# A change to a kernel

A Trainium2 kernel in raw Bass. Each change is traced through the code before it is run; then its result is given, and at the end why.

## The inputs

From the reference program:

~~~python
D_MODEL = 1024
BATCH = 1
SEQ = 128
DEPTH = 2
DEC_BATCH = 1
DEC_SEQ = 512
PAST_LEN = 128
GRID_W = 64
F_GROUPS = 4
F_GROUP_DIM = 64
F_WIDTH = F_GROUPS * F_GROUP_DIM
MLA_HEADS = 8
QK_NOPE = 64
QK_ROPE = 32
V_DIM = 64
Q_LORA = 256
KV_LORA = 128
MLA_WIDTH = MLA_HEADS * V_DIM
GLA_HEADS = 4
GLA_DK = 32
GLA_DV = 64
GLA_WIDTH = GLA_HEADS * GLA_DV
GLA_GATE_RANK = 16
GLA_TAU = 16.0
GLA_CHUNK = 64
D_FF = 4 * D_MODEL
N_BRANCH = 3
ROPE_BASE = 10000.0
NORM_EPS = 1e-6
Q_BLOCK = 128
IN_SIZES = (F_WIDTH, Q_LORA, KV_LORA, QK_ROPE, GLA_HEADS * GLA_DK, GLA_HEADS * GLA_DK,
            GLA_WIDTH, GLA_WIDTH, GLA_GATE_RANK, GLA_GATE_RANK, N_BRANCH * D_MODEL)
D_IN = F_WIDTH + Q_LORA + KV_LORA + QK_ROPE + 2 * GLA_HEADS * GLA_DK + 2 * GLA_WIDTH + 2 * GLA_GATE_RANK + N_BRANCH * D_MODEL
kernel_name = 'hybrid_fourier_mla_gla_prefix_dit_step'
~~~

The reference program's inputs, by name, type and shape:

~~~text
x_prompt: float32 [1, 128, 1024]
x_sample: float32 [1, 512, 1024]
c: float32 [1, 1024]
cache_mla_ckv: float32 [1, 2, 128, 128]
cache_mla_krope: float32 [1, 2, 128, 32]
state_gla: float32 [1, 2, 2, 4, 32, 64]
c_ctx: float32 [1024]
w_mod: float32 [2, 1024, 6144]
b_mod: float32 [2, 6144]
norm1_g: float32 [2, 1024]
w_in: float32 [2, 1024, 4544]
mla_q_norm_g: float32 [2, 256]
mla_kv_norm_g: float32 [2, 128]
w_q_up: float32 [2, 256, 768]
w_kv_up: float32 [2, 128, 1024]
gla_wa2_f: float32 [2, 16, 128]
gla_ba_f: float32 [2, 128]
gla_wa2_b: float32 [2, 16, 128]
gla_ba_b: float32 [2, 128]
gla_norm_g: float32 [2, 256]
w_o_fourier: float32 [2, 256, 1024]
w_o_mla: float32 [2, 512, 1024]
w_o_gla: float32 [2, 256, 1024]
w_out: float32 [2, 1024, 1024]
norm2_g: float32 [2, 1024]
w_ff1: float32 [2, 1024, 4096]
w_ff2: float32 [2, 4096, 1024]
final_norm_g: float32 [1024]
~~~

## The kernel

This version passes the check below. Parts that the changes do not touch are left out, as marked.

~~~python
from contextlib import ExitStack
import numpy as np
import concourse.bass as bass
from concourse import mybir
ALU = mybir.AluOpType
ACT = mybir.ActivationFunctionType
AX = mybir.AxisListType
F32 = mybir.dt.float32
F32R = mybir.dt.float32r
U8 = mybir.dt.uint8
P = 128
D = 1024
KT = D // P
DEPTH = 2
CTX = 128
LAT = 512
TOK = CTX + LAT
HALF = TOK // 2
GRID_W = 64
EPS = 1e-6
F_W = 256
FREQ = LAT // 2 + 1
Q_LORA = 256
KV_LORA = 128
HEADS = 8
NOPE = 64
ROPE = 32
V_DIM = 64
KEYS = TOK + CTX
QK = NOPE + ROPE
ATT_SCALE = float(QK) ** -0.5
G_HEADS = 4
G_DK = 32
G_DV = 64
CH = 128
NCH = TOK // CH
LEVELS = [64, 32, 16, 8, 4, 2, 1, 0]
TAU = 16.0
PER = 12 + 4 * KT + KT + 4 * 2 * KT
GATE0 = 12
MIX0 = GATE0 + KT
OUT0 = MIX0 + 3 * KT
FF0 = OUT0 + KT
FRONT_TILES, OUT_TILES, FF_BLOCKS = 12, KT, 4
MAIN = DEPTH * PER
RAW = 4
SPLIT = 2
NORM_LAG = (2, 2)
MIX_LAG = 4
HALVES = (1, 0)
PAIRS = FRONT_TILES + 5 * KT + OUT_TILES + FF_BLOCKS * 2 * KT
O_MIX = FRONT_TILES
O_OUT = O_MIX + 5 * KT
O_FF = O_OUT + OUT_TILES
GATE_GLUE, GATE_BLOCK, GATE_PREP, GATE_LEVEL = (5, 5, 6), (1, 1, 2, 2, 2), (8, 8), 11
G_PREP = sum(GATE_GLUE)
G_LEVELS = G_PREP + sum(GATE_BLOCK) + sum(GATE_PREP)
GATE_LAST = 7
G_LAST = 2 * KT * KT - GATE_LAST
assert G_LEVELS + 8 * GATE_LEVEL == 2 * KT * KT
UNITS = 6 * DEPTH
UNIT_PAIRS = KT // 2
MOD_PAIRS = UNITS * UNIT_PAIRS
START_PAIRS = 2 * UNIT_PAIRS
FIRST_PAIRS = START_PAIRS
def mods_after(s):
    l, i = divmod(s, PER)
    if MIX0 <= i < OUT0:
        m, q = divmod(i - MIX0, 3)
        return int(q == 0 or q == 2 and m in (3, 7))
    if OUT0 < i <= OUT0 + (4 if l == 0 else 2):
        return 1
    if l == 0 and i - FF0 in (1, 2):
        return 1
    if l == 0 and FF0 + KT < i < FF0 + 48:
        return int((i - FF0) % 16 in (9, 10, 12, 13))
    return 0
MOD_FROM = [START_PAIRS + sum(mods_after(t) for t in range(s)) for s in range(MAIN + 1)]
assert MOD_FROM[MAIN] == MOD_PAIRS
def stream_order():
    order = [("main", 0), ("main", 1)]
    for s in range(MAIN):
        if s + 2 < MAIN:
            order.append(("main", s + 2))
        order += [("mod", n) for n in range(2 * MOD_FROM[s], 2 * MOD_FROM[s + 1])]
    return order
ORDER = stream_order()
PLACE = {tile: t for t, tile in enumerate(ORDER)}
def unit_ends(s):
    if not 0 <= s < MAIN:
        return []
    return [n // UNIT_PAIRS for n in range(MOD_FROM[s], MOD_FROM[s + 1]) if n % UNIT_PAIRS == UNIT_PAIRS - 1]
SEVEN = 7
def first_seven(l, f):
    return 0 if f > 0 else 4 if l == 0 else 6
def by_sevens(s):
    i = s % PER
    if MIX0 <= i < OUT0:
        m, q = divmod(i - MIX0, 3)
        return m >= 1 and q < 2
    f, q = divmod(i - FF0, 2 * KT)
    return f >= 0 and q in range(first_seven(s // PER, f), KT)
def leads(s):
    i = s % PER
    return by_sevens(s) and ((i - MIX0) % 3 == 0 if i < OUT0 else (i - FF0) % 2 == 0)
def in_mix(s):
    return MIX0 <= s % PER < OUT0
def plain(s):
    return sum(not by_sevens(t) for t in range(s + 1))
def ring_entries():
    out = []
    for s in range(MAIN):
        if leads(s):
            out += [(s, n, False) for n in range(SEVEN)]
        elif not by_sevens(s):
            out += [(s, n, True) for n in range(2)]
    return out
def behind_norm(s):
    return s % PER in (FF0, FF0 + 1) or s in (0, PER, PER + 1)
ENTRIES = ring_entries()
IN_RING = [r for r, (s, n, whole) in enumerate(ENTRIES) if not behind_norm(s)]
RING_AT = {r: c for c, r in enumerate(IN_RING)}
RING = {s: r for r, (s, n, whole) in enumerate(ENTRIES) if n == 0}
LEADERS = [s for s in range(MAIN) if leads(s)]
BLOCK = {s: SEVEN * n for n, s in enumerate(LEADERS)}
PLAIN = [plain(s) for s in range(MAIN)]
def whole_product(o, l):
    if O_MIX <= o < O_OUT:
        m, q = divmod(o - O_MIX, 5)
        return m == 0 or q >= 2
    return o < O_FF or not by_sevens(l * PER + FF0 + o - O_FF)
def done(o, l=0):
    return sum(whole_product(n, l) for n in range(o + 1)) + (KT if o >= O_MIX else 0)
def blocks_until(s):
    return BLOCK[s] + 6 if leads(s) else BLOCK[s - 1] + 7
DONE = done(PAIRS - 1)
def product_of(s, half):
    l, i = divmod(s, PER)
    if i < MIX0:
        n = i + 1
    elif i < OUT0:
        m, q = divmod(i - MIX0, 3)
        n = done(O_MIX + 5 * m + (q if q < 2 else 3 + half))
    else:
        n = done(O_OUT + (i - OUT0), l)
    return l * DONE + n
def query_block(u):
    return (u + 1) % 5
def halves_in(lo, up):
    return range(lo // KT, up // KT)
SM_WQ = 0
SM_WK = SM_WQ + 2 * HEADS * P
SM_WV = SM_WK + HEADS * NOPE
SM_WA = SM_WV + HEADS * V_DIM
SM_CKV = SM_WA + 2 * P
SM_KR = SM_CKV + CTX
SM_ST = SM_KR + CTX
SM_N = SM_ST + 2 * G_HEADS * G_DV
V_BMOD = 0
V_N1 = V_BMOD + 6 * KT
V_N2 = V_N1 + KT
V_QG = V_N2 + KT
V_KVG = V_QG + 2
V_BA = V_KVG + 1
V_GG = V_BA + 2
V_N = V_GG + 2
C_ONE = 0
C_SEL = C_ONE + P
C_ID = C_SEL + 4
C_O128 = C_ID + P
C_B64 = C_O128 + P
C_DC = C_B64 + P
C_DS = C_DC + P
C_XC = C_DS + P
C_XS = C_XC + P
C_COS = C_XS + P
C_BM = C_COS + LAT
C_N = C_BM + G_HEADS * G_DV
U_DFT = 0
U_NEG = U_DFT + 2 * 4 * FREQ
U_ZFTOK = U_DFT + 2 * 4 * LAT
U_PQ = U_ZFTOK + NCH * F_W
U_ZFT = U_PQ + 4 * TOK
U_V = 0
U_KN = U_V + 6 * HEADS * V_DIM
U_KR = U_KN + 2 * KEYS
U_QN = U_KR + KEYS
U_QR = U_QN + 2 * TOK
U_P = U_QR + TOK
U_RT = U_P + 3 * TOK
U_E = 0
U_QK = U_E + 2 * 2 * TOK
U_T = U_QK + 2 * 2 * TOK
U_KT = U_T + G_HEADS * TOK
U_QD = U_KT + 8 * P
U_N = 2 * KT * TOK
BLOCKS = 5 * HEADS // 2
V_BANK = (4, 5, 4, 5, 0, 1)
FIRST_BANK = (3, 0, 1, 2, 3)
U_BANK = (0, 1, 2, 3)
assert U_RT + 2 * LAT <= U_N and U_QD + 2 * TOK <= U_N and U_ZFT + 2 * TOK <= U_N
LN = "natural_log"
EXP = "exp_and_others"
class Engine:
    def __init__(self, eng, per_layer, step=None):
        self.eng, self.per_layer, self.step = eng, per_layer, step
        self.n, self.layer = 0, 0
    def at(self, sem, n, layer=None):
        per, start = self.per_layer[id(sem)]
        return (self.layer if layer is None else layer) * per + n + start
    def link(self, ins):
        self.n += 1
        ins.then_inc(self.step, 1)
        self.eng.wait_ge(self.step, self.n)
def build(nc, xT, cond, first, stream, small, vecs, table, dft, mask, yT, ckvT_out, krT_out, st_out, x_kept):
    per_layer = {}
    at = [-(-nc.sbuf_base // 32) * 32]
    def sb(name, shape, dt=F32, size=4):
        t = nc.alloc_sbuf_tensor_at(name, shape, dt, offset=at[0])
        at[0] += -(-int(np.prod(shape[1:])) * size // 32) * 32
        return t
    with ExitStack() as ctx:
        x = sb("x", [P, KT, TOK])
        H = nc.alloc_sbuf_tensor_at("h_scratch", [P, 2 * KT * TOK], F32, offset=at[0])
        hh = sb("h_hi_parts", [P, KT, TOK], F32R)
        hl = sb("h_lo_parts", [P, KT, TOK], F32R)
        U = nc.alloc_sbuf_tensor_at("scratch", [P, U_N], F32, offset=at[0])
# ... lines 228 to 230 left out
        M = sb("merged", [P, KT, TOK])
# ... lines 232 to 239 left out
        cst = sb("tables", [P, C_N])
        msk = sb("level_masks", [P, len(LEVELS), P], U8, 1)
        cnd = sb("cond_raw", [P, KT, 2])
        csf = sb("cond_sigmoid", [P, KT, 2])
        cs = sb("cond_silu_columns", [P, KT, 32])
        modv = sb("modulation", [P, 6 * KT, 2])
        aff = sb("norm_scales", [P, 2, KT, 2])
        zero_eps = sb("zero_and_eps", [P, 2])
# ... lines 248 to 251 left out
        FB = sb("gate_prefix_sums", [P, 2, NCH, CH + 1])
# ... lines 253 to 262 left out
        assert at[0] <= nc.sbuf_usable_end, at[0] - nc.sbuf_usable_end
        ps = ctx.enter_context(nc.psum_tensor("ps", [P, 8, 512], F32))
        def sem(name, per=0, start=0):
            s = ctx.enter_context(nc.semaphore(name))
            per_layer[id(s)] = (per, start)
            return s
        raw_in = [sem(f"raw_in{j}") for j in range(RAW)]
        w_hi = sem("w_hi")
        w_ready = sem("w_ready")
        mm_done = sem("mm_done", DONE)
        pair_free = [sem(f"pair_free{j}", PAIRS // 2) for j in range(2)]
        mod_mm = sem("mod_mm")
        mod_row = sem("mod_row")
        mod_turned = sem("mod_turned")
        mod_read = sem("mod_read")
        x_squared = sem("x_squared", 2 * (KT - 2), KT)
        half_mm = sem("half_mm", 4)
        half_added = sem("half_added", 4)
        half_squared = sem("half_squared", 8)
        sums = sem("sums", 4, 1)
        meansq = sem("meansq", 4, 1)
        rstd = sem("rstd", 4, 1)
        first_hat = sem("first_hat")
        xhat = sem("xhat", 4 * KT, -KT // 2)
        h_hi = sem("h_hi", 4 * KT)
        h_ready = sem("h_ready", 4 * KT)
        lora_sq = sem("lora_sq", 1)
        zf_turned = sem("zf_turned", 1)
        gv_turned = sem("gv_turned", 1)
        zf_tok_ready = sem("zf_tok_ready", 1)
        gv_tok_ready = sem("gv_tok_ready", 1)
        lora_ms = sem("lora_ms", 1)
        lora_rstd = sem("lora_rstd", 1)
        lora_ready = sem("lora_ready", 1)
        la_mm = sem("la_mm", 1)
        la_u_ready = sem("la_u_ready", 2)
        la_log = sem("la_log", 2)
        prefix_ready = sem("prefix_ready", 1)
        dft_mm = sem("dft_mm", 4)
        f_cols = sem("f_cols", 1)
        r_sig = sem("r_sig", 2)
        gate_mm = sem("gate_mm", 2 * KT)
        gate_sb = sem("gate_sb", 2 * KT)
        gate_used = sem("gate_used", KT)
        x_back = [sem(f"x_back{k}", 16) for k in range(KT)]
        x_out = [sem(f"x_out{k}") for k in range(KT)]
        pq_act = sem("pq_act", 1)
        pq_dve = sem("pq_dve", 1)
        f_mm = sem("f_mm", 1)
# ... lines 312 to 376 left out
        dve_step = sem("dve_step")
# ... lines 378 to 393 left out
        G = lat[:, 0:3 * TOK].rearrange("p (b n) -> p b n", b=3)
# ... lines 395 to 400 left out
        DFT = U[:, U_DFT:U_DFT + 8 * FREQ].rearrange("p (a t n) -> p a t n", a=2, t=4)
        neg_sin = U[:, U_NEG:U_NEG + P]
        PQ = U[:, U_PQ:U_PQ + 4 * TOK].rearrange("p (a n) -> p a n", a=4)
# ... lines 404 to 412 left out
        E = U[:, U_E:U_E + 4 * TOK].rearrange("p (b a n) -> p b a n", b=2, a=2)
# ... lines 414 to 416 left out
        QD = U[:, U_QD:U_QD + 2 * TOK].rearrange("p (d n) -> p d n", d=2)
        KD = x[:, 3:5, :]
        OT = gqk
        OSQ = FB[:, :, :, :].rearrange("p d c n -> p (d c n)")[:, 0:2 * TOK].rearrange("p (t n) -> p t n", t=2)
        OR = lat[:, 0:2 * TOK].rearrange("p (t n) -> p t n", t=2)
# ... lines 422 to 427 left out
        def tab(c, n=P, rows=slice(0, P)):
            return cst[rows, c:c + n]
        def vl(l, c, n=1):
            return vec[:, l * V_N + c:l * V_N + c + n]
        def halves(ap):
            return ap.rearrange("p (h n) -> p h n", h=2)
        def pair(o):
            return ps[:, 2 * (o % 2):2 * (o % 2) + 2, 0:HALF]
        def groups(o):
            p = pair(o)
            return ((0, p[:, 0, 0:CTX], slice(0, CTX)), (1, p[:, 0, CTX:HALF], slice(CTX, HALF)),
                    (1, p[:, 1, :], slice(HALF, TOK)))
        def first_space(n):
            if n < 10:
                return U[:, n * D:(n + 1) * D]
            return H[:, (n - 10) * D:(n - 9) * D]
        def half_cols(h):
            return slice(h * HALF, (h + 1) * HALF)
        def half_groups(h):
            return ((0, slice(0, CTX)), (1, slice(CTX, HALF))) if h == 0 else ((1, slice(HALF, TOK)),)
        def copies(s):
            return pair_sb[in_mix(s)]
        def mrow(u):
            return mod_row_sb[in_mix(MOD_FROM.index((u + 1) * UNIT_PAIRS) - 1 if u > 1 else 0)]
        def quarter(t, r, c):
            return t[:, 4 * r:4 * r + 4, half_cols(c)]
        QUARTER = ((0, 0), (0, 1), (1, 1), (1, 0))
        def diff(mix, n):
            if mix:
                return mix_full_a[:, n, :, :] if n < 3 else mix_full_b[:, :, :]
            return quarter(M, *QUARTER[n])
        def diff_lo(mix, n):
            if mix:
                return diff_hi_a[:, n, :, :] if n < 3 else diff_hi_b[:, :, :]
            return quarter(diff_lo_ff, *QUARTER[n])
        def diff_hi(mix, n):
            if mix:
                return (mix_hi_a[:, :, :], mix_hi_b[:, :, :], quarter(hh, 0, 1), quarter(hl, 0, 1))[n]
            return diff_hi_a[:, n, :, :] if n < 3 else diff_hi_b[:, :, :]
        def moving(mix, n):
            at_ = {0: (0, 0), 1: (1, 0), 5: (1, 1)}
            if n in at_:
                return quarter(hh, *at_[n]), quarter(hl, *at_[n])
            d = {2: 0, 3: 1, 4: 2, 6: 3}[n]
            return diff_hi(mix, d), diff_lo(mix, d)
        def raw_half(s, n):
            return raw[:, PLACE["main", s] % RAW, 4 * n:4 * n + 4, :]
        def block_source(s, n):
            return (raw_half(s, 0), raw_half(s, 1), s1_sb[in_mix(s)], raw_half(s + 1, 0), raw_half(s, 0),
                    raw_half(s, 1), raw_half(s + 1, 1))[n]
        def early_place(low, r):
            s, n, _ = ENTRIES[r]
            if s % PER >= FF0:
                return early_w_ff[:, 4 * (s % PER - FF0) + 2 * low + n, :, :]
            if s % PER == 0:
                return early_w_a[:, 2 * low + n, :, :]
            return (early_w_b_lo if low else early_w_b_hi)[:, n, :, :]
        def place(w, r):
            if r not in RING_AT:
                return early_place(int(w is wl), r)
            c = RING_AT[r]
            return w[:, c % 4 // 2, 4 * (c % 2):4 * (c % 2) + 4, :]
        def weight(w, s, k):
            return place(w, RING[s] + k // 4)[:, k % 4, :]
        def block_bank(s, n):
            odd = not in_mix(s) and s % PER % 4 != FF0 % 4
            return ((0, 1, 2, 3, 0, 2, 3), (4, 5, 2, 3, 4, 2, 3))[odd][n]
        def branch_banks(b):
            return ps[:, 2:4, 0:HALF] if b == 1 else ps[:, 4:6, 0:HALF]
        def by_scale(p, k):
            return p == 1 and k % 2 == 0
        def unit_bank(u):
            return 6 + u % 2
        def level(buf, q, s, t):
            return buf[:, q, :].rearrange("p (c g t s) -> p c g t s", c=NCH, t=2, s=s)[:, :, :, t, :]
        def prefix(d, s, t, shift):
            return FB[:, d, :, shift:shift + CH].rearrange("p c (g t s) -> p c g t s", t=2, s=s)[:, :, :, t, :]
        def middle(d, s):
            m = FB[:, d, :, 0:CH].rearrange("p c (g t s) -> p c g t s", t=2, s=s)[:, :, :, 1, 0:1]
            return m.to_broadcast([P, NCH, CH // (2 * s), s])
        block = ctx.enter_context(nc.Block())
        @block.sync
        def _(sp):
            for n in range(2 * FIRST_PAIRS):
                sp.dma_start(first_space(n), first[n]).then_inc(first_in[n // 2], 16)
            for t, (kind, n) in enumerate(ORDER):
                j = t % RAW
                if t >= RAW:
                    was, i = ORDER[t - RAW]
                    if was == "main" and by_sevens(i):
                        sp.wait_ge(block_lo, blocks_until(i))
                    elif was == "main":
                        sp.wait_ge(w_ready, PLAIN[i])
                    else:
                        sp.wait_ge(mod_mm, i // 2 + 1)
                sp.dma_start(raw[:, j, :, :].rearrange("p k n -> p (k n)"), stream[t]).then_inc(raw_in[j], 16)
            for n in range(KT):
                ks, cols = slice(n % 4 * 2, n % 4 * 2 + 2), half_cols(HALVES[n // 4])
                sp.wait_ge(fin_y, 2 * n + 2)
                sp.dma_start(yT[:, ks, cols], M[:, ks, cols]).then_inc(y_out, 16)
            sp.wait_ge(y_out, 16 * KT)
        @block.gpsimd
        def _(pool):
# ... lines 531 to 536 left out
            def block_sums(s):
# ... lines 538 to 542 left out
                if b > 0:
                    pool.wait_ge(block_lo, b - SEVEN + 3)
                nc.gpsimd.tensor_tensor(s1, a21, a22, ALU.add).then_inc(block_sum, 1)
                pool.wait_ge(block_sum, 4 * b // SEVEN + 1)
                nc.gpsimd.tensor_tensor(a21, a11, a21, ALU.subtract).then_inc(block_sum, 1)
# ... lines 548 to 553 left out
            def full_h(n):
                for k, cols, g in ((2 * n, half_cols(1), 1), (2 * n + 1, half_cols(1), 1),
                                   *((2 * n + 1, c, g) for g, c in half_groups(0))):
                    ins = nc.gpsimd.tensor_scalar(M[:, k, cols], M[:, k, cols], modv[:, 3 * KT + k, g:g + 1], None, ALU.add)
                if n == 3:
                    ins.then_inc(lower_full, 1)
# ... lines 560 to 597 left out
        def _(pe):
            e = Engine(pe, per_layer)
            mm = nc.tensor.matmul
            def k_step(out, s, k, hi, lo, first, last):
                for n, (w, a) in enumerate(((wh, hi), (wh, lo), (wl, hi))):
                    for h in range(2):
                        ins = mm(out[:, h, :], weight(w, s, k), a[:, k, h * HALF:(h + 1) * HALF],
                                 start=(first and n == 0), stop=(last and n == 2))
                if last:
                    ins.then_inc(mm_done, 1)
            def tile_ready(i):
                pe.wait_ge(w_ready, PLAIN[e.layer * PER + i])
            def banks_read(o):
                pe.wait_ge(pair_free[o % 2], e.at(pair_free[o % 2], o // 2))
            def product(out, i, hi, lo, ks=range(KT)):
                for k in ks:
                    k_step(out, e.layer * PER + i, k, hi, lo, k == ks[0], k == ks[-1])
            def half_step(o, s, k, h, hi, lo):
                for n, (w, a) in enumerate(((wh, hi), (wh, lo), (wl, hi))):
                    last = mm(pair(o)[:, h, :], weight(w, s, k), a[:, k, half_cols(h)],
                              start=(k == 0 and n == 0), stop=(k == KT - 1 and n == 2))
                if k == KT - 1:
                    last.then_inc(mm_done if h == HALVES[1] else half_mm, 1)
            def half_mean_square(h, n, squared):
                pe.wait_ge(sums, e.at(sums, n))
                mm(ps[:, 4 + h, 0:HALF], tab(C_ONE), M[:, 0, half_cols(h)], start=True, stop=False)
                pe.wait_ge(half_squared, e.at(half_squared, squared))
                mm(ps[:, 4 + h, 0:HALF], tab(C_ONE), M[:, KT - 1, half_cols(h)],
                   start=False, stop=True).then_inc(meansq, 1)
            def last_two(b, o, i, hi, lo):
                for p, h in enumerate(HALVES):
                    for j in range(2):
                        if p == 0:
                            tile_ready(i + j)
                            banks_read(o + j)
                        for k in range(KT):
                            half_step(o + j, e.layer * PER + i + j, k, h, hi, lo)
                            if p == 1 and j == 0 and k == 3:
                                half_mean_square(HALVES[0], 2 * b + 1, 4 * b + 2)
                        if p == 1:
                            modulation(i + j)
# ... lines 639 to 655 left out
            def first_step(o, i, k, h, p):
                s = e.layer * PER + i
                for n, (w, a) in enumerate(((wh, hh), (wh, hl), (wl, hh))):
                    last = mm(pair(o)[:, h, :], weight(w, s, k), a[:, k, half_cols(h)],
                              start=(k == 0 and n == 0), stop=(k == KT - 1 and n == 2))
                if k == KT - 1 and p == 1:
                    last.then_inc(mm_done, 1)
# ... lines 663 to 693 left out
            def turn_unit(u):
                pe.wait_ge(mod_row, u + 1)
                for j in range(4):
                    last = mm(ps[:, unit_bank(u), 4 * j:4 * j + 4], mrow(u)[:, j * P:(j + 1) * P],
                              tab(C_SEL, 4), start=True, stop=True)
                last.then_inc(mod_turned, 1)
            def modulation(i):
                s = e.layer * PER + i
                for u in unit_ends(s - 2):
                    turn_unit(u)
                for n in range(MOD_FROM[s], MOD_FROM[s + 1]):
                    mod_pair(n)
            def mean_square():
                pe.wait_ge(sums, 1)
                for h in range(2):
                    mm(ps[:, 4 + h, 0:HALF], tab(C_ONE), M[:, 0, half_cols(h)], start=True, stop=False)
                pe.wait_ge(x_squared, KT)
                for h in range(2):
                    last = mm(ps[:, 4 + h, 0:HALF], tab(C_ONE), M[:, KT - 1, half_cols(h)], start=False, stop=True)
                last.then_inc(meansq, 1)
# ... lines 714 to 756 left out
            def turn(out, src, rows=P):
                return nc.tensor.transpose(out, src, tab(C_ID))
# ... lines 759 to 866 left out
                def value_tokens(c):
                    mm(ps[:, V_BANK[c], :], ckvT[:, c * P:(c + 1) * P], sm[:, SM_WV:SM_WV + HEADS * V_DIM],
                       start=True, stop=True).then_inc(v_mm, 1)
# ... lines 870 to 891 left out
                def turn_probs(n):
                    u, a = divmod(n, 2)
                    pe.wait_ge(p_ready, e.at(p_ready, n + 1))
                    if n >= 1:
                        pe.wait_ge(pt_sb, e.at(pt_sb, n))
                    for c in range(5 if query_block(u) else 1):
                        last = turn(ps[:, 4 + c // 3, (c % 3) * P:(c % 3 + 1) * P], pb[:, n % 3, c * P:(c + 1) * P])
                    last.then_inc(pt_mm, 1)
# ... lines 900 to 1060 left out
        def _(act):
# ... lines 1062 to 1083 left out
            def split_next(i):
                for n in range(2):
                    cast_entry(RING[e.layer * PER + i] + 4 + n)
            def hid_by_sevens(f, q, o):
                act.wait_ge(pair_free[q % 2], e.at(pair_free[q % 2], (o + q) // 2 + 1))
                e.link(fn(gqk[:, q % 2, :], gqk[:, q % 2, :], ACT.Relu))
                act.wait_ge(hid_ready, e.at(hid_ready, KT * f + q - 1))
                fn(hid[:, q % 2, :], gqk[:, q % 2, :], ACT.Square).then_inc(hid_sq, 1)
                act.wait_ge(hid_sq, e.at(hid_sq, KT * f + q + 1))
                copy(uh[:, q, :], hid[:, q % 2, :]).then_inc(hid_hi, 1)
            def pair_step(s, n):
                if n in (0, 2, 4):
                    act.wait_ge(block_mm, BLOCK[s] + n + 1)
                    if n == 4:
                        act.wait_ge(p57_sb, BLOCK[s] // SEVEN + 1)
                    ready = (p1_sb, p5_sb, u2_sb)[n // 2]
                    copy(copies(s)[n // 2], ps[:, block_bank(s, n), 0:HALF]).then_inc(ready, 1)
                cast_entry(RING[s] + n + 4)
            def pair_by_sevens(f, q, o, first):
                for n in range(SEVEN):
                    pair_step(e.layer * PER + FF0 + 2 * KT * f + q, n)
                    if n == 1 and not first:
                        hid_by_sevens(f, q - 1, o)
                hid_by_sevens(f, q, o)
            def cast_diff(mix, n):
                act.wait_ge(diff_sum, e.at(diff_sum, (0 if mix else 4) + n + 1))
                copy(diff_hi(mix, n), diff(mix, n)).then_inc(diff_cast, 1)
            def full_h(n):
                for k, cols, g in ((2 * n, half_cols(1), 1), (2 * n + 1, half_cols(1), 1),
                                   *((2 * n + 1, c, g) for g, c in half_groups(0))):
                    ins = fn(M[:, k, cols], M[:, k, cols], ACT.Identity, bias=modv[:, 3 * KT + k, g:g + 1])
                if n == 1:
                    ins.then_inc(upper_full, 1)
            def first_gate(m):
                act.wait_ge(gate_scratch_free, e.at(gate_scratch_free, 1 + m))
                fn(G[:, 0, :], x[:, m, :], ACT.Sigmoid).then_inc(gate_used, 1)
            def unit_row(u):
                act.wait_ge(mod_mm, UNIT_PAIRS * (u + 1))
                if u >= 1:
                    act.wait_ge(mod_turned, u)
                copy(mrow(u), ps[:, unit_bank(u), :]).then_inc(mod_row, 1)
            def modulation(i):
                for u in unit_ends(e.layer * PER + i - 1):
                    unit_row(u)
            def square(k):
                fn(M[:, k, :], x[:, k, :], ACT.Square).then_inc(x_squared, 1)
            def rsqrt(dst, src, link):
                link(fn(dst, src, ACT.Ln, bias=eps))
                return fn(dst, dst, ACT.Exp, scale=-0.5)
            def norm_factor():
                act.wait_ge(meansq, 1)
                rsqrt(halves(R), ps[:, 4:6, 0:HALF], e.link).then_inc(rstd, 1)
            def half_norm_factor(h, n, layer):
                act.wait_ge(meansq, e.at(meansq, n, layer))
                rsqrt(R[:, half_cols(h)], ps[:, 4 + h, 0:HALF], e.link).then_inc(rstd, 1)
            def half_square(k, h):
                cols = half_cols(h)
                fn(M[:, k, cols], x[:, k, cols], ACT.Square).then_inc(half_squared, 1)
            def last_two(b, i):
                for j in range(2):
                    act.wait_ge(half_added, e.at(half_added, 2 * b + j + 1))
                    half_square(KT - 2 + j, HALVES[0])
                    if j == 0:
                        split_next(i + 1)
                half_norm_factor(HALVES[0], 2 * b + 1, e.layer)
                if b == 1 and e.layer + 1 == DEPTH:
                    act.preload_act_table_set(LN)
                act.wait_ge(pair_free[0], e.at(pair_free[0], (O_OUT + OUT_TILES) // 2 if b == 0 else PAIRS // 2))
                half_square(KT - 2, HALVES[1])
                modulation(i)
            def last_square(b):
                act.wait_ge(pair_free[1], e.at(pair_free[1], (O_OUT + OUT_TILES) // 2 if b == 0 else PAIRS // 2))
                half_square(KT - 1, HALVES[1])
            def norm_part(n, p, k):
                cols = half_cols(HALVES[p])
                for g, gcols in half_groups(HALVES[p]):
                    shift = modv[:, 3 * n * KT + k, g:g + 1]
                    if by_scale(p, k):
                        ins = fn(M[:, k, gcols], M[:, k, gcols], ACT.Identity, bias=shift, scale=aff[:, n, k, g:g + 1])
                    else:
                        ins = fn(hh[:, k, gcols], M[:, k, gcols], ACT.Identity, bias=shift)
                if by_scale(p, k):
                    e.link(ins)
                    ins = copy(hh[:, k, cols], M[:, k, cols])
                ins.then_inc(h_hi, 1)
            def norm(n, layer, b, i):
                act.wait_ge(mod_read, 6 * layer + (2 if n == 0 else 5))
                for p in range(2):
                    for k in range(KT):
                        act.wait_ge(xhat, e.at(xhat, 2 * KT * n + KT * p + k + 1, layer))
                        norm_part(n, p, k)
                        if p == 0 and k == 2:
                            modulation(i)
                            act.preload_act_table_set(LN)
                        if p == 0 and k == 3:
                            last_square(b)
                        if p == 0 and k == 5:
                            half_norm_factor(HALVES[1], 2 * b + 2, e.layer)
            def first_norm():
                act.wait_ge(mod_read, 2)
                for p in range(2):
                    for k in range(KT):
                        if by_scale(p, k):
                            act.wait_ge(first_hat, k // 2 + 1)
                        else:
                            act.wait_ge(xhat, k + 1 if p == 0 else KT + k // 2 + 1)
                        norm_part(0, p, k)
            act.wait_ge(cond_in, 16)
            fn(csf[:, :, :], cnd[:, :, :], ACT.Sigmoid).then_inc(cond_sig, 1)
            act.preload_act_table_set(LN)
            for k in range(KT):
                act.wait_ge(x_in[k // 4], 16)
                square(k)
            unit_row(0)
            act.wait_ge(eps_set, 1)
            norm_factor()
            for r in range(2):
                cast_entry(r)
            unit_row(1)
            for r in range(2, 4):
                cast_entry(r)
            first_norm()
            for e.layer in range(DEPTH):
                for q in range(FRONT_TILES):
                    if q == 0:
                        split_next(q)
                    act.wait_ge(mm_done, e.at(mm_done, q + 1))
# ... lines 1211 to 1223 left out
                    if q == 4:
                        act.wait_ge(lora_ms, e.at(lora_ms, 1))
                        for a in range(2):
                            fn(halves(M[:, 6 + a, :]), ps[:, 4 + 2 * a:6 + 2 * a, 0:HALF], ACT.Ln, bias=eps)
                        e.link(fn(M[:, 5, 0:1], M[:, 5, 0:1], ACT.Copy))
                        fn(M[:, 6:8, :], M[:, 6:8, :], ACT.Exp, scale=-0.5).then_inc(lora_rstd, 1)
                    if q == 6:
# ... lines 1231 to 1237 left out
                        for d in range(2):
                            ins = fn(la_e[d], la_e[d], ACT.Exp, scale=-1.0)
                        e.link(ins)
                        for d in range(2):
                            fn(la_e[d], la_e[d], ACT.Ln, bias=1.0).then_inc(la_log, 1)
# ... lines 1243 to 1270 left out
                def exponent(n):
                    i = query_block(n // 2)
                    act.wait_ge(negmax, e.at(negmax, n + 1))
                    if n >= 3:
                        act.wait_ge(pt_mm, e.at(pt_mm, n - 2))
                    b = 2 * (n % 2)
                    src = ps[:, b:b + 2, 0:HALF] if i else ps[:, b:b + 1, 0:CTX]
                    dst = halves(pb[:, n % 3, :]) if i else pb[:, n % 3, 0:CTX].unsqueeze(1)
                    fn(dst, src, ACT.Exp, bias=stat[:, 0, n % 4:n % 4 + 1],
                       accum_out=stat[:, 1, n % 4:n % 4 + 1]).then_inc(exp_done, 1)
                def probs_turned(n):
                    u, a = divmod(n, 2)
                    act.wait_ge(pt_mm, e.at(pt_mm, n + 1))
                    if u >= 2:
                        act.wait_ge(pv_mm, e.at(pv_mm, u - 1))
                    if query_block(u):
                        copy(pT[u % 2][:, a, 0:3 * P], ps[:, 4, 0:3 * P])
                        ins = copy(pT[u % 2][:, a, 3 * P:5 * P], ps[:, 5, 0:2 * P])
                    else:
                        ins = copy(pT[u % 2][:, a, 0:P], ps[:, 4, 0:P])
                    ins.then_inc(pt_sb, 1)
                def gate_halves(lo, up):
                    for j in halves_in(lo, up):
                        t, h = divmod(j, 2)
                        act.wait_ge(gate_mm, e.at(gate_mm, j + 1))
                        if e.layer > 0 and h == 0:
                            act.wait_ge(x_out[t], 16)
                        copy(x[:, t, h * HALF:(h + 1) * HALF], ps[:, 7 - h, 0:HALF]).then_inc(gate_sb, 1)
                        if h == 1:
                            split_next(GATE0 + t)
# ... lines 1301 to 1324 left out
                def decays(lv):
                    act.wait_ge(e_diff, e.at(e_diff, lv + 1))
                    fn(E[:, lv % 2, :, :], E[:, lv % 2, :, :], ACT.Exp, scale=1 / TAU).then_inc(e_exp, 1)
# ... lines 1328 to 1357 left out
                act.wait_ge(og_ms, e.at(og_ms, 1))
                rsqrt(OR.rearrange("p t (h n) -> p (t h) n", h=2), ps[:, 4:8, 0:HALF], e.link).then_inc(og_rstd, 1)
                for k in range(6, KT):
                    act.wait_ge(og_cat, e.at(og_cat, k - 5))
                    copy(uh[:, k, :], M[:, k, :]).then_inc(cat_hi, 1)
                for m in range(KT):
# ... lines 1364 to 1384 left out
                    if m == KT - 1:
                        for k in range(KT - 1):
                            copy(hh[:, k, :], M[:, k, :]).then_inc(m_hi, 1)
                    split_next(i + 2)
                    modulation(i + 2)
                act.wait_ge(gate_scratch_free, e.at(gate_scratch_free, 1 + KT))
                copy(hh[:, KT - 1, :], M[:, KT - 1, :]).then_inc(m_hi, 1)
                act.preload_act_table_set(LN)
                for q in range(OUT_TILES - 2):
# ... lines 1394 to 1444 left out
        def _(dve):
# ... lines 1446 to 1448 left out
            def low(dst, full, hi):
                return tt(dst, full, hi.bitcast(F32), ALU.subtract)
            def low_entry(r):
                if r >= len(ENTRIES):
                    return
                s, n, whole = ENTRIES[r]
                if whole:
                    dve.wait_ge(w_hi, 2 * PLAIN[s] - 1 + n)
                    ins = low(place(wl, r), raw_half(s, n), place(wh, r))
                    if n == 1:
                        ins.then_inc(w_ready, 1)
                    return
                dve.wait_ge(block_hi, BLOCK[s] + n + 1)
                low(place(wl, r), block_source(s, n), place(wh, r)).then_inc(block_lo, 1)
            def split_next(i):
                for n in range(2):
                    low_entry(RING[e.layer * PER + i] + 4 + n)
            def hid_low(f, q):
                dve.wait_ge(hid_hi, e.at(hid_hi, KT * f + q + 1))
                low(ul[:, q, :], hid[:, q % 2, :], uh[:, q, :]).then_inc(hid_ready, 1)
            def pair_step(s, o, n, tiles):
# ... lines 1470 to 1477 left out
                if n == 3:
                    dve.wait_ge(p5_sb, no)
                    tt(p57, bank, p5, ALU.add).then_inc(p57_sb, 1)
                if n == 5:
                    tt(tiles[0][:, half_cols(1)], bank, u2, ALU.add).then_inc(pair_free[o % 2], 1)
                if n == 6:
                    tt(tiles[1][:, half_cols(0)], bank, u2, ALU.add).then_inc(pair_free[(o + 1) % 2], 1)
                low_entry(RING[s] + n + 4)
                if n == 4:
# ... lines 1487 to 1489 left out
            def pair_by_sevens(f, q, o, first):
                for n in range(SEVEN):
# ... lines 1492 to 1496 left out
                    if f == 0 and first and n == 1:
                        low_diff(False, 3)
                    if n == 0 and not first:
                        hid_low(f, q - 2)
                    if n == 2 and not first:
                        hid_low(f, q - 1)
            def quarter_in_full(n):
                ins = tt(diff(True, n), quarter(hh, *QUARTER[n]).bitcast(F32), quarter(hl, *QUARTER[n]).bitcast(F32), ALU.add)
                if n >= 1:
                    e.link(ins)
            def make_diff(mix, n):
                b11, b12, b22, b21 = (diff(mix, c) for c in range(4))
                base = 0 if mix else 4
                if n == 2:
                    dve.wait_ge(diff_sum, e.at(diff_sum, base + 1))
                if n == 3:
                    dve.wait_ge(diff_sum, e.at(diff_sum, base + 3))
                dst, a, b = ((b11, b12, b11), (b12, b22, b12), (b22, b22, b11), (b21, b21, b22))[n]
                tt(dst, a, b, ALU.subtract).then_inc(diff_sum, 1)
            def low_diff(mix, n):
                dve.wait_ge(diff_cast, e.at(diff_cast, (0 if mix else 4) + n + 1))
                low(diff_lo(mix, n), diff(mix, n), diff_hi(mix, n)).then_inc(diff_ready, 1)
            def unit_read(u):
# ... lines 1520 to 1524 left out
                bias = vl(l, V_BMOD + part * KT, KT).rearrange("p (c j) -> p c j", c=2).unsqueeze(3)
                ins = tt(modv[:, cols, :].rearrange("p (c j) a -> p c j a", c=2),
                         ps[:, unit_bank(u), 0:16].rearrange("p (j c a) -> p c j a", j=4, c=2),
                         bias.to_broadcast([P, 2, 4, 2]), ALU.add)
                if part in (1, 4):
                    e.link(ins)
                    n = part // 3
                    gain = vl(l, V_N1 if n == 0 else V_N2, KT).unsqueeze(2).to_broadcast([P, KT, 2])
                    ins = stt(aff[:, n, :, :], modv[:, cols, :], 1.0, gain, ALU.add, ALU.mult)
                ins.then_inc(mod_read, 1)
            def modulation(i):
                for u in unit_ends(e.layer * PER + i - 3):
                    unit_read(u)
            def add_square(k):
                dve.wait_ge(x_squared, e.at(x_squared, square_of[0] + k + 1))
                ins = tt(M[:, 0, :], M[:, 0, :], M[:, k, :], ALU.add)
                if k < KT - 2:
                    e.link(ins)
                else:
                    ins.then_inc(sums, 1)
            square_of = [-KT]
            def add_half(k, o, gate, h):
                for g, src, cols in groups(o):
                    if (cols.start >= HALF) == (h == 1):
                        ins = stt(x[:, k, cols], src, modv[:, gate * KT + k, g:g + 1], x[:, k, cols], ALU.mult, ALU.add)
                return ins
            def half_sum(b, p):
                cols = half_cols(HALVES[p])
                dve.wait_ge(half_squared, e.at(half_squared, 4 * b + 2 * p + 1))
                tt(M[:, 0, cols], M[:, 0, cols], M[:, KT - 2, cols], ALU.add).then_inc(sums, 1)
            def last_two(b, o, i, gate):
                for j in range(2):
                    dve.wait_ge(half_mm, e.at(half_mm, 2 * b + j + 1))
                    add_half(KT - 2 + j, o + j, gate, HALVES[0]).then_inc(half_added, 1)
                    if j == 0:
                        add_square(KT - 3)
                        split_next(i)
                half_sum(b, 0)
                split_next(i + 1)
                dve.wait_ge(mm_done, e.at(mm_done, done(o, e.layer)))
                add_half(KT - 2, o, gate, HALVES[1]).then_inc(pair_free[0], 1)
            def last_add(o, gate):
                dve.wait_ge(mm_done, e.at(mm_done, done(o, e.layer)))
                add_half(KT - 1, o, gate, HALVES[1]).then_inc(pair_free[1], 1)
            def hat(n, p, k):
                if by_scale(p, k):
                    cols = half_cols(HALVES[p])
                    return tt(M[:, k, cols], x[:, k, cols], R[:, cols], ALU.mult)
                for g, cols in half_groups(HALVES[p]):
                    ins = stt(M[:, k, cols], x[:, k, cols], aff[:, n, k, g:g + 1], R[:, cols], ALU.mult, ALU.mult)
                return ins
            def norm_low(n, layer, p, k):
                dve.wait_ge(h_hi, e.at(h_hi, 2 * KT * n + KT * p + k + 1, layer))
                if by_scale(p, k):
                    cols = half_cols(HALVES[p])
                    ins = low(hl[:, k, cols], M[:, k, cols], hh[:, k, cols])
                else:
                    for g, cols in half_groups(HALVES[p]):
                        ins = stt(hl[:, k, cols], M[:, k, cols], modv[:, 3 * n * KT + k, g:g + 1],
                                  hh[:, k, cols].bitcast(F32), ALU.add, ALU.subtract)
                ins.then_inc(h_ready, 1)
            def norm(n, layer, b, o, i, gate, ahead=3):
                dve.wait_ge(mod_read, 6 * layer + (2 if n == 0 else 5))
                for j in range(2 * KT + ahead):
                    if j >= ahead:
                        norm_low(n, layer, *divmod(j - ahead, KT))
                    if j % KT == 0 and j < 2 * KT:
                        dve.wait_ge(rstd, e.at(rstd, 2 * b + j // KT + 1))
                    if j < 2 * KT:
                        hat(n, *divmod(j, KT)).then_inc(xhat, 1)
                    if j == 2:
                        half_sum(b, 1)
                        modulation(i)
                    if j == 3:
                        last_add(o + 1, gate)
                    if j == KT - 1:
                        modulation(i + 1)
            def first_norm(ahead=2):
                dve.wait_ge(mod_read, 2)
                for p in range(2):
                    for k in range(KT + ahead):
                        if k < KT and not by_scale(p, k):
                            hat(0, p, k).then_inc(xhat, 1)
                        if k >= ahead:
                            norm_low(0, 0, p, k - ahead)
                        if p == 0 and k in (1, 2):
                            low_entry(k + 1)
            def mix_low(k):
                dve.wait_ge(m_hi, e.at(m_hi, k + 1))
                low(hl[:, k, :], M[:, k, :], hh[:, k, :]).then_inc(m_ready, 1)
            def add_to_x(k, o, gate):
                for g, src, cols in groups(o):
                    ins = stt(x[:, k, cols], src, modv[:, gate * KT + k, g:g + 1], x[:, k, cols], ALU.mult, ALU.add)
                return ins
            v.memset(zero, 0.0)
            v.memset(eps, EPS).then_inc(eps_set, 1)
            e.link(v.memset(cs[:, :, :], 0.0))
            dve.wait_ge(cond_in, 16)
            dve.wait_ge(cond_sig, 1)
# ... lines 1624 to 1634 left out
            for e.layer in range(DEPTH):
                for q in range(FRONT_TILES):
# ... lines 1637 to 1641 left out
                    if q == 4:
                        dve.wait_ge(lora_rstd, e.at(lora_rstd, 1))
                        e.link(ts(M[:, 6, :], M[:, 6, :], ATT_SCALE, None, ALU.mult))
                        for t in range(2):
                            stt(cq[:, t, :], cq[:, t, :], vl(e.layer, V_QG + t), M[:, 6, :], ALU.mult, ALU.mult)
                        stt(ckvT[:, 0:TOK], ckvT[:, 0:TOK], vl(e.layer, V_KVG), M[:, 7, :], ALU.mult, ALU.mult).then_inc(lora_ready, 1)
                    if q == 7:
                        v.memset(FB[:, :, :, 0], 0.0)
                        for d in range(2):
                            dve.wait_ge(la_log, e.at(la_log, d + 1))
                            e.link(stt(la_u[d], la_u[d], 0.0, la_e[d], ALU.min, ALU.subtract))
                        for d in range(2):
                            for c in range(NCH):
                                ins = v.tensor_tensor_scan(FB[:, d, c, 1:CH + 1], la_u[d][:, c * CH:(c + 1) * CH],
                                                           zero.to_broadcast([P, CH]), 0.0, ALU.add, ALU.min)
                        ins.then_inc(prefix_ready, 1)
                    if q == 8:
# ... lines 1659 to 1687 left out
                def value_tokens(c):
                    dve.wait_ge(v_mm, e.at(v_mm, c + 1))
                    cp(v_tok[:, c, :], ps[:, V_BANK[c], :]).then_inc(v_dve, 1)
# ... lines 1691 to 1693 left out
                def rope(p):
                    b = p % 2
                    dve.wait_ge(kq_mm, e.at(kq_mm, 5 * p + 4))
                    bank = 7 if p else FIRST_BANK[3]
                    tt(rt[0:64, 0, :], ps[0:64, bank, :], tab(C_COS, LAT, slice(0, 64)), ALU.mult)
                    e.link(tt(rt[0:64, 1, :], ps[64:128, bank, :], tab(C_COS, LAT, slice(64, 128)), ALU.mult))
                    for g in range(2):
                        ins = tt(qr[b][64 * g:64 * g + 64, CTX:TOK], rt[0:64, 0, :], rt[0:64, 1, :], ALU.add)
                    ins.then_inc(q_rope, 1)
                def maximum(n):
                    i = query_block(n // 2)
                    b = 2 * (n % 2)
                    src = ps[:, b:b + 2, 0:HALF] if i else ps[:, b:b + 1, 0:CTX]
                    v.tensor_reduce(stat[:, 0, n % 4:n % 4 + 1], src, AX.XY, ALU.max, negate=True).then_inc(negmax, 1)
                def normalise(n):
                    dve.wait_ge(exp_done, e.at(exp_done, n + 1))
                    e.link(v.reciprocal(stat[:, 2, n % 4:n % 4 + 1], stat[:, 1, n % 4:n % 4 + 1]))
                    p = pb[:, n % 3, 0:TOK if query_block(n // 2) else CTX]
                    ts(p, p, stat[:, 2, n % 4:n % 4 + 1], None, ALU.mult).then_inc(p_ready, 1)
                value_tokens(0)
                value_tokens(1)
                rope(0)
                def gate_splits(lo, up):
                    for j in halves_in(lo, up):
                        if j % 2 == 1:
                            split_next(GATE0 + j // 2)
# ... lines 1720 to 1722 left out
                def decay_difference(d, dst, lo_):
                    tt(dst.rearrange("p (c n) -> p c n", c=NCH), FB[:, d, :, CH:CH + 1].to_broadcast([P, NCH, CH]),
                       FB[:, d, :, lo_:lo_ + CH], ALU.subtract).then_inc(gd_diff, 1)
# ... lines 1726 to 1747 left out
                def differences(lv):
                    s, b = LEVELS[lv], lv % 2
                    if lv >= 2:
                        dve.wait_ge(level_ready, e.at(level_ready, lv - 1))
                    tt(level(E[:, b], 0, s, 1), prefix(0, s, 1, 1), middle(0, s), ALU.subtract)
                    tt(level(E[:, b], 0, s, 0), middle(1, s), prefix(1, s, 0, 0), ALU.subtract)
                    tt(level(E[:, b], 1, s, 0), middle(0, s), prefix(0, s, 0, 1), ALU.subtract)
                    tt(level(E[:, b], 1, s, 1), prefix(1, s, 1, 0), middle(1, s), ALU.subtract).then_inc(e_diff, 1)
# ... lines 1756 to 1831 left out
                for m in range(KT):
# ... lines 1833 to 1846 left out
                    for b in range(3):
# ... lines 1848 to 1865 left out
                        if b == 2:
                            tt(out, out, halves(tmp), ALU.add).then_inc(gate_scratch_free, 1)
                        if m == 0:
                            for n in ((1,), (2,), (3,))[b]:
# ... lines 1870 to 1951 left out
    def dft(n):
        a = 2 * np.pi * (np.outer(np.arange(n), np.arange(n)) % n) / n
        return np.stack([np.cos(a), np.sin(a)]) / np.sqrt(n * 64)
# ... lines 1955 to 1976 left out
def layer_inputs(w, l):
    def tile(mat):
        return mat.reshape(KT, P, P).transpose(1, 0, 2).reshape(P, KT * P)
    def cols(mat, n):
        return [tile(mat[:, P * j:P * (j + 1)]) for j in range(n)]
# ... lines 1982 to 2009 left out
    small[:, SM_KR:SM_KR + CTX] = np.tile(w["cache_mla_krope"][0, l].T, (4, 1))
# ... lines 2011 to 2017 left out
def fm(a):
    return a.T.reshape(-1, P, a.shape[0]).transpose(1, 0, 2)
def kernel(**inputs):
# ... lines 2021 to 2036 left out
    args = [nc.dram_tensor(n, a.shape, mybir.dt.from_np(a.dtype), kind="ExternalInput").ap() for n, a in arrays.items()]
    args += [nc.dram_tensor(f"out_{n}", s, F32, kind="ExternalOutput").ap() for n, s in outs.items()]
    x_kept = nc.dram_tensor("x_kept", [P, KT, TOK], F32, kind="Internal").ap()
# ... lines 2040 to 2046 left out
~~~

## The check

Each version is built for the chip and then run in the instruction-level simulator with its race detector on. The run must end, and the outputs must be finite and agree with the reference within bounds. A version can fail by a data race, a semaphore race, a deadlock, NaN or inf, wrong values, a read of memory that it has not written, or a refusal by the build. The simulator fills memory that was never written with NaN and refuses most reads of bytes that still belong to an earlier tile.

## Change 1, to the kernel above

~~~diff
--- before.py
+++ after.py
@@ -48,6 +48,7 @@
 NORM_LAG = (2, 2)
 MIX_LAG = 4
 HALVES = (1, 0)
+HI_BY_VECTOR = (6, 7)
 PAIRS = FRONT_TILES + 5 * KT + OUT_TILES + FF_BLOCKS * 2 * KT
 O_MIX = FRONT_TILES
 O_OUT = O_MIX + 5 * KT
@@ -284,7 +285,7 @@
         rstd = sem("rstd", 4, 1)
         first_hat = sem("first_hat")
         xhat = sem("xhat", 4 * KT, -KT // 2)
-        h_hi = sem("h_hi", 4 * KT)
+        h_hi = sem("h_hi", 4 * KT - 2 * len(HI_BY_VECTOR))
         h_ready = sem("h_ready", 4 * KT)
         lora_sq = sem("lora_sq", 1)
         zf_turned = sem("zf_turned", 1)
@@ -496,6 +497,11 @@
             return ps[:, 2:4, 0:HALF] if b == 1 else ps[:, 4:6, 0:HALF]
         def by_scale(p, k):
             return p == 1 and k % 2 == 0
+        def by_vector(p, k):
+            return p == 0 and k in HI_BY_VECTOR
+        def hi_made(n, p, k):
+            made = [not by_vector(a, b) for a in range(2) for b in range(KT)]
+            return n * sum(made) + sum(made[:p * KT + k + 1])
         def unit_bank(u):
             return 6 + u % 2
         def level(buf, q, s, t):
@@ -1170,8 +1176,9 @@
                 act.wait_ge(mod_read, 6 * layer + (2 if n == 0 else 5))
                 for p in range(2):
                     for k in range(KT):
-                        act.wait_ge(xhat, e.at(xhat, 2 * KT * n + KT * p + k + 1, layer))
-                        norm_part(n, p, k)
+                        if not by_vector(p, k):
+                            act.wait_ge(xhat, e.at(xhat, 2 * KT * n + KT * p + k + 1, layer))
+                            norm_part(n, p, k)
                         if p == 0 and k == 2:
                             modulation(i)
                             act.preload_act_table_set(LN)
@@ -1183,6 +1190,8 @@
                 act.wait_ge(mod_read, 2)
                 for p in range(2):
                     for k in range(KT):
+                        if by_vector(p, k):
+                            continue
                         if by_scale(p, k):
                             act.wait_ge(first_hat, k // 2 + 1)
                         else:
@@ -1574,7 +1583,12 @@
                     ins = stt(M[:, k, cols], x[:, k, cols], aff[:, n, k, g:g + 1], R[:, cols], ALU.mult, ALU.mult)
                 return ins
             def norm_low(n, layer, p, k):
-                dve.wait_ge(h_hi, e.at(h_hi, 2 * KT * n + KT * p + k + 1, layer))
+                if by_vector(p, k):
+                    for g, cols in half_groups(HALVES[p]):
+                        ins = ts(hh[:, k, cols], M[:, k, cols], modv[:, 3 * n * KT + k, g:g + 1], None, ALU.add)
+                    e.link(ins)
+                else:
+                    dve.wait_ge(h_hi, e.at(h_hi, hi_made(n, p, k), layer))
                 if by_scale(p, k):
                     cols = half_cols(HALVES[p])
                     ins = low(hl[:, k, cols], M[:, k, cols], hh[:, k, cols])
~~~

### Trace

1. The hunks, in order.
 - Constant `HI_BY_VECTOR = (6, 7)`.
 - `h_hi` per-layer count: 32 becomes 32 - 4 = 28.
 - New helpers `by_vector(p, k)` and `hi_made(n, p, k)`.
 - ACT `norm`: the `xhat` wait and `norm_part` are skipped at p=0, k=6 and 7.
 - ACT `first_norm`: the same skip by `continue`.
 - DVE `norm_low`: for those two tiles a `ts` writes `hh[:, k, cols]` from `M[:, k, cols]` plus `modv`, then `e.link`. Other tiles wait on `h_hi` at `hi_made`.

2. Counts on `h_hi`. `made` holds 16 flags, two of them False, so its sum is 14. For n=0, p=0: k=0 gives 1 and k=5 gives 6. For p=1: k=0 gives 6+1 = 7 and k=7 gives 14. For n=1: 15 up to 28. The per-layer value is 28, so layer 1 starts at 28. ACT increments once per `norm_part`, 14 per norm. In the p=1 by-scale case only the final `copy` carries `h_hi`, the last activation before it being linked through `act_step`. Every printed wait meets exactly its own increment. The printed lines show no other waiter. The left-out part of `first_two` could hold one; the printed `first_step` uses `hh` and `hl` together, which `h_ready` serves.

3. Does skipping ACT's `xhat` waits disturb later ones? `hat` still increments `xhat` for every tile it handled before, so ACT at p=1, k=0 waits 9 in `norm`, and in `first_norm` p=1, k=1 waits 8+0+1 = 9. Thresholds rise along the same increments. The side work in ACT `norm` at k=2, 3 and 5 lies outside the new `if`, and 6 and 7 carry none, so nothing is dropped with them.

4. Legality and values. `ts(hh, M, modv[:, .., g:g+1], None, ALU.add)` is a VectorE tensor_scalar with one [P,1] fp32 pointer scalar, all in SBUF. The destination is F32R, a dtype that DVE already writes to `hl`. `HALVES[0]` is 1, so `half_groups(1)` yields the single group `(1, slice(320, 640))`. The shift index `3 * n * KT + k` is the one ACT used with scale 1, so the value is M + shift as before. `by_scale(0, k)` is False, so the following `stt` computes M + shift - hh.

5. Does that `stt` see the new `hh`? It reads bytes written by the `ts` just ahead on the same engine. The Trainium skill's VectorE page says that the DRAIN does not make a same-engine read-after-write safe, so a semaphore is needed. `e.link(ins)` increments `dve_step` and waits for it. Closed for `hh`.

6. Could the new write of `hh` overtake earlier readers? In `norm`, half 1 of the previous products is behind `dve.wait_ge(half_mm, ...)` in `last_two`, and PE matmuls complete in order. By `norm_low(6)` DVE has also waited on ACT's `h_hi` for k=5, so ACT's history up to there is covered. At the start, `hh[:, 6]` and `hh[:, 7]` occupy elements 3840 to 5119 of `H`, overlapping first tiles 13 and 14. ACT's `unit_row(1)` waits `mod_mm` at 8, and ACT's later `h_hi` increments carry that order to DVE. No conflict there.

7. The other operand of the `ts` is `M[:, 6, 320:640]`. Its writer is `hat(n, 0, 6)`, a DVE `stt` carrying `xhat`. Before the change the reader in `norm_low` stood behind `h_hi` for k=6, which ACT raised only after waiting for `xhat` of k=6: a full circle through ACT. That wait is gone for this tile. Does another wait replace it?

8. `first_norm`, `ahead=2`, p=0, by hand:
 - k=0: `hat(0)`, `xhat` becomes 1.
 - k=5: `hat(5)` makes `xhat` 6; `norm_low(3)` waits `h_hi` 4.
 - k=6: `hat(6)` writes `M[:, 6]`, `xhat` 7; `norm_low(4)` waits `h_hi` 5, which ACT raises after `xhat >= 5`.
 - k=7: `hat(7)`, `xhat` 8; `norm_low(5)` waits `h_hi` 6, raised after `xhat >= 6`.
 - k=8: no hat; `norm_low(6)` takes the new branch and issues the `ts` on `M[:, 6]` at once.
 `low_entry` runs only at k=1 and 2, and this loop has no `rstd` wait or `modulation`. The highest hat completion known to DVE is number 6, that of k=5. Hat number 7 is the one being read, and no wait reaches it. The `e.link` of this branch comes after the read.

9. Is tile 7 exposed too? Its `ts` is issued after the link of tile 6. That link waits for an instruction issued after `hat(7)`, and VectorE is strict FIFO, so `hat(7)` is complete. Tile 7 is ordered; tile 6 alone is bare.

10. In steady-state `norm`, `ahead=3`: j=6 issues `hat(6)`; j=7 does `norm_low(4)`, `hat(7)` and `modulation(i + 1)`; j=8 does `norm_low(5)`, a wait on `rstd`, then the first p=1 hat; j=9 issues the `ts`. The `h_hi` waits again reach only `xhat` 6. ACT raises the second `rstd` after its k=5 part, with `meansq` from a PE instruction in the left-out part of `first_two`; if PE had waited there on a late enough `h_ready`, tile 6 might be covered. This cannot be settled here, but step 8 does not depend on it.

11. Does distance excuse the bare read? Between `hat(6)` and the `ts` stand the low part of tile 4, `hat(7)` and the low part of tile 5. The VectorE page measured that one intervening DVE op removed the stale read on the chip, so silicon may well return right values. The check, however, uses a race detector, and the code shows how it orders such pairs. `make_diff` at n=2 reads `b11` written at n=0, with the n=1 subtraction between, and still has `dve.wait_ge(diff_sum, e.at(diff_sum, base + 1))`, a wait on DVE's own increment. Both norms likewise hold `dve.wait_ge(mod_read, ...)`, DVE's own semaphore. ACT's `hid_sq` wait has the same form. Printed same-engine read-after-write pairs are ordered by a semaphore rather than by distance.

12. Deadlock: the `e.link` in `norm_low` waits only for DVE's just-issued `ts`, and ACT needs nothing from it at p=0. `h_ready` still rises once per tile. No cycle appears.

13. Weighing: counts, values, legality and the `hh` hazards hold. The fault met first is the read of `M[:, 6, 320:640]` by the `ts` in `first_norm`, which no semaphore orders after `hat(0, 0, 6)` on any schedule. The forecast is a reported data race in SBUF; the remaining doubt is whether the detector tolerates the three instructions between.

Verdict before the run: it fails with a data race (chance of passing: 17 in 100).

### Result

The version failed with a data race.

~~~text
RaceCondition: Single-core race (core 0)
READ(merged_57) without proper synchronization with prior op WRITE(merged_57) which is DVE instruction #32, but this READ is only synchronized with DVE instructions through #30.
Prior Instruction I-19394 : DVE TensorScalarPtr out=[dt.float32@merged_57_set+4160:[[5120, 128], [1, 320]]] in=[dt.float32@x_49_set+4160:[[5120, 128], [1, 320]], dt.float32@norm_scales_72_set+13:[[32, 128], [1, 1]], dt.float32@gla_q_k_82_set+320:[[1280, 128], [1, 320]]] op0=AluOpType.mult reverse0=False op1=AluOpType.mult reverse1=False apply_transpose=False is_tensor_scalar_addr=False is_scalar_tensor_tensor=True is_tensor_tensor_scan=False negate_second_output=False  update:S[xhat]++1
Current Instruction I-19400 : DVE TensorScalarPtr out=[dt.float32r@h_hi_parts_51_set+4160:[[5120, 128], [1, 320]]] in=[dt.float32@merged_57_set+4160:[[5120, 128], [1, 320]], dt.float32@modulation_71_set+13:[[96, 128], [1, 1]]] op0=AluOpType.add reverse0=False op1=AluOpType.bypass reverse1=False apply_transpose=False is_tensor_scalar_addr=False is_scalar_tensor_tensor=False is_tensor_tensor_scan=False negate_second_output=False  update:S[dve_step]++1
~~~

## Trying a fix

Steps 7 to 9 found it: the write of `merged`, DVE #32 with `xhat`, is `hat(0, 0, 6)`; the read is the new `ts`, I-19400, synchronized only through #30. A wait on `xhat` must precede the `ts`, with `first_norm`'s raw count of `k + 1`, because `e.at` subtracts four.

~~~diff
--- before.py
+++ after.py
@@ -1585,4 +1585,6 @@
             def norm_low(n, layer, p, k):
                 if by_vector(p, k):
+                    hats = k + 1 if n == layer == 0 else e.at(xhat, 2 * KT * n + KT * p + k + 1, layer)
+                    dve.wait_ge(xhat, hats)
                     for g, cols in half_groups(HALVES[p]):
                         ins = ts(hh[:, k, cols], M[:, k, cols], modv[:, 3 * n * KT + k, g:g + 1], None, ALU.add)
~~~

Tile 6 waits for `xhat` 7 and tile 7 for 8 in `first_norm`; the later norms use the thresholds that ACT used before. Each hat is issued before its wait, so none can block itself. Further increments come in order from the same engine, and no count changes. The remaining risk is a left-out waiter on `h_hi` or a left-out reader of `hh` or `M` that relied on ACT; the printed lines make that unlikely. Chance of passing: 85 in 100.

The patched version passed the check.

The run confirms that waiting for the hat's own completion ends the race; the patched version was not run on a chip. The patch cures the fault and keeps the moved work on VectorE. For tile 7 it adds order that tile 6's link already gives, per step 9, and in `norm` the wait may repeat order that left-out lines already give. No run tested it there alone.

## Why change 1 failed

The checker decides the case by its rule, seen in its message: a DVE read of a DVE write needs synchronization, whatever the issue order. Before the change, `h_hi` of k = 6, raised only after ACT's `xhat` wait, protected DVE's read of these bytes in `norm_low`.

On the chip (not run), the Trainium skill's VectorE page measured that one intervening DVE op removes the stale read. Three intervene here, so by that measurement only the checker objects.

The trace in hindsight. The verdict before the run was right, and step 8 decided it. Step 3 is false at "ACT at p=1, k=0 waits 9 in `norm`": 9 is only the argument for n = 0. `e.at` gives 9 - 4 + 32 = 37 for n = 0 of layer 1, and 25 - 4 = 21 for n = 1 of layer 0. Its conclusion stands. The `xhat` 6 that step 10 gives for `norm` is wrong in the same way: for k = 5 the count is 22 - 4 = 18 for n = 1 of layer 0 and 6 - 4 + 32 = 34 for n = 0 of layer 1. The tile that the waits reach is still k = 5. Step 2 names `act_step`, which no printed line shows. Steps 2 and 10 also name `first_two`, which no printed line shows. Step 10 rested on left-out PE lines, and neither result settles whether that later case was bare; the patched version waits there too. The doubt of step 13 about the three instructions between is settled: the checker does not accept them as ordering.

To carry over. When work moves from another engine onto the engine that produced its input, check whether the dropped cross-engine wait was also what proved the producer complete, and count which completion the remaining waits reach.
